# A change to a kernel

A Trainium2 kernel in raw Bass. Each change is traced through the code before it is run; then its result is given, and at the end why.

## The inputs

From the reference program:

~~~python
D_MODEL = 2048
BATCH = 1
SEQ = 512
DEPTH = 1
DEC_BATCH = 8
DEC_SEQ = 1
PAST_LEN = 2048
PAGE_SIZE = 128
MIX_WIDTH = D_MODEL
ATTN_WIDTH = MIX_WIDTH // 2
N_ATTN_HEADS = 8
DV = ATTN_WIDTH // N_ATTN_HEADS
DK = DV // 2
D_INNER = MIX_WIDTH - ATTN_WIDTH
SSM_HEADDIM = 64
N_SSM_HEADS = D_INNER // SSM_HEADDIM
N_GROUPS = 2
HEADS_PER_GROUP = N_SSM_HEADS // N_GROUPS
D_STATE = 128
CONV_W = 4
CONV_DIM = D_INNER + 2 * N_GROUPS * D_STATE
CHUNK = 128
Q_BLOCK = 128
D_FF = 4 * D_MODEL
PLE_DIM = 256
D_PROJ = 3 * ATTN_WIDTH + D_INNER + CONV_DIM + N_SSM_HEADS
NORM_EPS = 1e-6
SUBLN_EPS = 1e-5
kernel_name = "hymba_diffattn_ssd_step"
~~~

The reference program's inputs, by name, type and shape:

~~~text
x_prompt: float32 [1, 512, 2048]
x_sample: float32 [8, 1, 2048]
p_prompt: float32 [1, 1, 512, 256]
p_sample: float32 [1, 8, 1, 256]
cache_k: float32 [1, 160, 128, 8, 128]
cache_v: float32 [1, 160, 128, 8, 128]
page_table: int32 [8, 16]
state_ssm: float32 [1, 8, 16, 64, 128]
state_conv: float32 [1, 8, 3, 1536]
g_mix: float32 [1, 2048]
w_in: float32 [1, 2048, 5648]
lambda_q1: float32 [1, 64]
lambda_k1: float32 [1, 64]
lambda_q2: float32 [1, 64]
lambda_k2: float32 [1, 64]
w_subln: float32 [1, 128]
conv_w: float32 [1, 4, 1536]
conv_b: float32 [1, 1536]
dt_bias: float32 [1, 16]
a_log: float32 [1, 16]
d_skip: float32 [1, 16]
w_ssm_norm: float32 [1, 1024]
w_out: float32 [1, 2048, 2048]
g_ffn: float32 [1, 2048]
w_up: float32 [1, 2048, 8192]
w_down: float32 [1, 8192, 2048]
w_ple: float32 [1, 256, 2048]
w_ple_norm: float32 [1, 2048]
w_ple_gate: float32 [1, 2048, 2048]
g_final: float32 [2048]
~~~

## The kernel

This version passes the check below. Parts that the changes do not touch are left out, as marked.

~~~python
from contextlib import ExitStack
import concourse.bass as bass
from concourse import mybir
F32 = mybir.dt.float32
F32R = mybir.dt.float32r
I32 = mybir.dt.int32
ALU = mybir.AluOpType
ACT = mybir.ActivationFunctionType
AX = mybir.AxisListType.X
P = 128
D_MODEL = 2048
KT = D_MODEL // P
SEQ = 512
NB = 8
T = SEQ + NB
HALF = T // 2
QB = SEQ // P
PAST = 2048
PAGES = PAST // P
POOL = NB * PAGES + NB * PAGES // 4
AW = 1024
NH = 8
DK = 64
SCALE = DK ** -0.5
# ... lines 25 to 29 left out
CONV_DIM = 1536
CW = 4
CT = CONV_DIM // P
D_PROJ = 3 * AW + 1024 + CONV_DIM + NSH
D_FF = 4 * D_MODEL
CHUNKS = D_FF // 512
# ... lines 36 to 40 left out
TQ, TK, TV, TX = 0, 8, 16, 24
# ... lines 42 to 47 left out
SL_DT = 4 * 22
SL_OUT = SL_DT + 2
SL_MLP = SL_OUT + 32
SL_PLE = SL_MLP + 16 * CHUNKS
SL_GATE = SL_PLE + 8
SL_ALL = SL_GATE + 32
G_DT = 22
G_OUT = 23
G_MLP = G_OUT + 8
G_PLE = G_MLP + 10 * CHUNKS
G_GATE = G_PLE + 8
def at(c, k, i):
    return c if i is None else i * k + c
class Chain:
    def __init__(self, eng, sem):
        self.eng, self.sem, self.n = eng, sem, 0
# ... lines 64 to 67 left out
def build(nc, d, d_out):
    ctx = ExitStack()
    with ctx:
# ... lines 71 to 77 left out
        def sb(name, shape, dt, where, delta=0):
            return nc.alloc_sbuf_tensor_at(name, [P] + shape, dt, offset=off[where] + delta)[:]
        raw = sb("raw", [2, 1024], F32, "RAW")
        wh = sb("wh", [2, 1024], F32R, "WH")
        wl = sb("wl", [2, 1024], F32R, "WL")
        uh = sb("uh", [KT, T], F32R, "UH")
        ul = sb("ul", [KT, T], F32R, "UL")
        pj = sb("pj", [PT, T], F32, "PJ")
        G_MIX, G_FFN, G_PLN, G_SSM, G_SUB, G_CB = 0, 16, 32, 48, 56, 57
# ... lines 87 to 95 left out
        ident = const("ident", [P])
        ones = const("ones", [P])
        causal = const("causal", [P])
        rstd = const("rstd", [T])
        gcol = const("gcol", [G_CB + CT])
        cwcol = const("cwcol", [CW * CT])
        cst = const("cst", [CT, NB * 3])
        dtt = const("dtt", [T])
        lamc = const("lamc", [4, DK])
        lams = const("lams", [8])
        epsc = const("epsc", [2])
        ssx = const("ssx", [8])
        hcol = const("hcol", [4])
        rowm = const("rowm", [NB])
        nmx = const("nmx", [3, 2])
        sums = const("sums", [3, 2])
        ptab = const("ptab", [NB * PAGES], I32)
        rsum = const("rsum", [3, 2])
# ... lines 114 to 119 stand in the diff
        cstrow = sb("cstrow", [CONV_DIM], F32, "XX", 17408)
        kpage = sb("kpage", [4, AW], F32, "XX")
        sc = sb("sc", [NB, PAGES + 1, 16], F32, "XX", 16384)
        qbc = sb("qbc", [2, AW], F32, "XX", 25088)
        zst = sb("zst", [2, T], F32, "XX", 33280)
        qtok1 = sb("qtok1", [AW], F32, "XX", 33280)
        xsg = sb("xsg", [KT, NB], F32, "XX", 24576)
        vpage = [sb("vpage0", [4, AW], F32, "XX"), sb("vpage1", [4, AW], F32, "RAW")]
# ... lines 128 to 155 left out
            t = sb(name, shape, F32, "XX", mpos[0])
# ... lines 157 to 187 left out
        hT = pj[:, 0:KT, :]
        eT = pj[:, KT:2 * KT, :]
# ... lines 190 to 195 left out
        sq = sb("sq", [2, T], F32, "XX")
        tm = sb("tm", [2, T], F32, "XX", 4160)
# ... lines 198 to 203 left out
        ps = ctx.enter_context(nc.psum_tensor("ps", [P, 8, 512], F32))
        q_scr = nc.dram_tensor("q_scr", (NB, AW), F32, kind="Internal").ap()
        z_scr = nc.dram_tensor("z_scr", (8, P, T), F32, kind="Internal").ap()
        bc_scr = nc.dram_tensor("bc_scr", (NB, 4, NS), F32, kind="Internal").ap()
        names = {}
        def sem(name):
            names[name] = ctx.enter_context(nc.semaphore(name))
            return names[name]
        raw_landed = [sem("raw_landed0"), sem("raw_landed1")]
        hi_ready, lo_ready, w_used = sem("hi_ready"), sem("lo_ready"), sem("w_used")
# ... lines 214 to 222 stand in the diff
        s_qt, s_qtc, s_qscr, s_qbc = sem("q_turned"), sem("q_rows"), sem("q_stored"), sem("q_spread")
        s_pt = sem("page_table_landed")
        s_kp = [sem(f"k_landed{i}") for i in range(4)]
        s_km, s_kr = sem("k_multiplied"), sem("k_reduced")
        s_zst, s_zout = sem("z_staged"), sem("z_stored")
# ... lines 228 to 261 left out
        z_q, z_s, z_rt, z_o, z_h, z_l = (sem("gated_sq"), sem("gated_sum"), sem("gated_rms"),
                                        sem("gated_norm"), sem("mix_hi"), sem("mix_lo"))
        h_x, h_p, h_pt, h_pc = sem("x3_landed"), sem("p_landed"), sem("p_turned"), sem("p_hi")
        h_pl = sem("p_lo")
# ... lines 266 to 273 stand in the diff
        def y_quarter(u):
            q, r_ = u // 4, u % 4
            n = P if q < QB else NB
            dst = yt[:, q] if q < QB else ys[0:NB]
            c0, c1 = r_ * 512, (r_ + 1) * 512
            return ps[0:n, Y_BANKS[u % 7], :], dst[:, c0:c1], ssx[0:n, q:q + 1], gfin[0:n, c0:c1]
# ... lines 280 to 285 left out
        halves = lambda ap: ap.rearrange("p (h n) -> p h n", h=2)
        GB = [0, 4]
        def bank_view(g, m):
            b = GB[g % 2] + 2 * m
            return ps[:, b:b + 2, 0:HALF]
        def group_view(g):
            b = GB[g % 2]
            return ps[:, b:b + 4, 0:HALF].rearrange("p (m h) n -> p m h n", h=2)
        @block.sync
        def _(sp):
            for q in range(QB):
                sp.dma_start(xt[:, q, :], d["x_prompt"][0, q * P:(q + 1) * P, :]).then_inc(s_x, 16)
            sp.dma_start(xs[0:NB, :], d["x_sample"][:, 0, :]).then_inc(s_xs, 16)
            def load(src, c, per=0, i=None, elems=1024, k=4):
                sp.wait_ge(lo_ready, at(c + 1, per, i))
                dst = raw[:, c % 2, 0:elems].rearrange("p (k n) -> p k n", k=k)
# ... lines 302 to 383 left out
            src = d["state_ssm"][0].rearrange("b h p n -> (h p) b n")
            dst = d_out["ssm_sample"][0].rearrange("b h p n -> (h p) b n")
# ... lines 386 to 450 left out
        def _(act):
            A = act.activation
            chain = Chain(act, act_step)
            act.sem_inc(s_zout, 16)
            vec = lambda name: d[name][0].rearrange("(t p) -> t p", p=P)
            act.dma_start(grow[G_MIX:G_MIX + 16], vec("g_mix")).then_inc(s_small, 16)
            act.dma_start(grow[G_FFN:G_FFN + 16], vec("g_ffn")).then_inc(s_small, 16)
            act.dma_start(grow[G_PLN:G_PLN + 16], vec("w_ple_norm")).then_inc(s_small, 16)
            act.dma_start(grow[G_SSM:G_SSM + 8], vec("w_ssm_norm")).then_inc(s_small, 16)
            act.dma_start(grow[G_SUB:G_SUB + 1], vec("w_subln")).then_inc(s_small, 16)
            act.dma_start(grow[G_CB:G_CB + CT], vec("conv_b")).then_inc(s_small, 16)
            act.dma_start(cwrow[0:CW * CT], d["conv_w"][0].rearrange("j (t p) -> (j t) p", p=P))\
                .then_inc(s_small, 16)
            act.dma_start(cstrow[0:NB * 3], d["state_conv"][0].rearrange("b j n -> (b j) n"))\
# ... lines 465 to 518 stand in the diff
            A(vstok[0:NB, :].rearrange("p (b n) -> p b n", b=2), ps[0:NB, 6:8, :], ACT.Copy).then_inc(s_vso, 1)
            for t in range(NH):
                for tok, b, turned, done in ((ktok, 2 * t % 4, s_kt, s_kto), (vtok, (2 * t + 1) % 4, s_vt, s_vto)):
                    act.wait_ge(turned, t + 1)
                    A(tok[:, :, t * P:(t + 1) * P], ps[:, b, :].rearrange("p (q n) -> p q n", q=QB),
                      ACT.Copy).then_inc(done, 1)
# ... lines 525 to 529 left out
            A(sc, sc, ACT.Exp, scale=SCALE).then_inc(s_dex, 1)
            UN = NH * QB
            def a_exp(u):
                n = (u % QB + 1) * P
                act.wait_ge(a_nm, u + 1)
                for c in range(2):
                    A(se[:, u % 3, c, 0:n], se[:, u % 3, c, 0:n], ACT.Exp, bias=nmx[:, u % 3, c:c + 1],
                      scale=SCALE, accum_out=sums[:, u % 3, c:c + 1]).then_inc(a_e, 1)
# ... lines 538 to 555 left out
            def a_tap(j):
# ... lines 557 to 560 left out
                A(yb[:, j % 3, 0:SEQ], pj[:, TX + j, 0:SEQ], ACT.Identity,
                  bias=gcol[:, G_CB + j:G_CB + j + 1],
                  scale=cwcol[:, 3 * CT + j:3 * CT + j + 1]).then_inc(c_i, 1)
# ... lines 564 to 641 left out
            def gated_root(g):
                act.wait_ge(z_s, g + 1)
                A(halves(tmp[:, g]), ps[:, 2 * g:2 * g + 2, 0:HALF], ACT.Sqrt, bias=epsc[:, 0:1],
                  scale=1.0 / 512).then_inc(z_rt, 1)
# ... lines 646 to 655 left out
            act.wait_ge(n_o, NH + 1)
            for t in range(NH):
                A(uh[:, t], pj[:, TQ + t, :], ACT.Copy).then_inc(z_h, 1)
# ... lines 659 to 664 left out
            for t in range(8):
                act.wait_ge(z_o, t + 1)
                A(uh[:, 8 + t], pj[:, TY + t, :], ACT.Copy).then_inc(z_h, 1)
            for k in range(2):
                act.wait_ge(h_pt, k + 1)
                A(ph[:, k, 0:SEQ], ps[:, 2 * k, :], ACT.Copy).then_inc(h_pc, 1)
                A(ph[:, k, SEQ:T], ps[:, 2 * k + 1, 0:NB], ACT.Copy).then_inc(h_pc, 1)
            def square(c, per, i):
                act.wait_ge(h_e, at(c + 1, per, i))
# ... lines 674 to 687 stand in the diff
                    .then_inc(h_rt, 1)
            def hidden(c, per, i, slot, m):
                act.wait_ge(m_t, at(2 * (c + 1), 2 * per, i))
                act.wait_ge(m_l, at(c + 1, per, i))
                chain(A(sq, tm, ACT.Square))
                A(hh[:, slot, 2 * m:2 * m + 2], sq, ACT.Copy).then_inc(m_q, 1)
# ... lines 694 to 714 left out
            up(SL_PLE - 22, 2 * CHUNKS - 2, 0, 0, None, 1)
            down(SL_PLE - 14, 0, None)
            def h_split(j):
                act.wait_ge(group_free, G_PLE - 8 + j + 3)
                A(uh[:, 2 * j:2 * j + 2], hT[:, 2 * j:2 * j + 2], ACT.Copy).then_inc(s_uh, 1)
            act.wait_ge(w_used, SL_PLE - 16 + 2)
            for j in range(1, 8):
                hi(SL_PLE - 6 + j)
# ... lines 723 to 763 stand in the diff
              scale=1.0 / D_MODEL).then_inc(h_rt, 1)
            act.wait_ge(y_s, 2)
            for q in range(QB + 1):
                act.wait_ge(y_t, 4 * q + 1)
                src, dst, rms, _ = y_quarter(4 * q)
                A(dst, src, ACT.Copy, scale=rms).then_inc(y_c, 1)
        @block.gpsimd
        def _(pool):
            step = Chain(pool, pool_step)
            pool.sem_inc(s_km, 1)
# ... lines 774 to 780 left out
            pool.affine_select(out=rowm[0:NB], in_=rowm[0:NB], compare_op=ALU.not_equal, fill=0.0, base=0,
                               pattern=[[-1, NB]], channel_multiplier=1).then_inc(s_const, 1)
            pool.memset(ones, 1.0).then_inc(s_const, 1)
            pool.memset(epsc[:, 0:1], EPS).then_inc(s_const, 1)
            pool.memset(epsc[:, 1:2], EPS_SUB).then_inc(s_const, 1)
# ... lines 786 to 845 left out
            pool.wait_ge(z_l, KT)
            step(pool.memset(acc, 0.0))
            pool.sem_inc(h_a, 1)
            def add_squares(c, per, i):
                pool.wait_ge(h_q, at(c + 1, per, i))
                step(pool.tensor_tensor(acc, acc, sq[:, 0], ALU.add))
                ins = pool.tensor_tensor(acc, acc, sq[:, 1], ALU.add)
                ins.then_inc(h_a, 1)
                pool.wait_ge(h_a, at(c + 2, per, i))
            n0 = step.n
# ... lines 856 to 858 left out
            step.n = n0 + 8
            pool.wait_ge(h_rt, 1)
            step(pool.memset(acc, 0.0))
            n0 = step.n
            with pool.Fori(0, 8) as i:
                step.n = i * 1 + n0
                add_squares(8, 1, i)
            step.n = n0 + 8
# ... lines 867 to 877 stand in the diff
                _, dst, _, gain = y_quarter(4 * q)
                pool.tensor_tensor(dst, dst, gain, ALU.mult).then_inc(y_p, 1)
        @block.tensor
        def _(pe):
            pe.sem_inc(w_used, 2)
            pe.sem_inc(s_vu, 2)
# ... lines 884 to 915 stand in the diff
                s = c % 2
                n = len(kts)
                for x, (k, xh, xl) in enumerate(kts):
                    for m in range(ms):
                        a = k * kstep + m * mstep
                        h_, l_ = wh[:, s, a:a + P], wl[:, s, a:a + P]
                        st, en = first and x == 0, last and x == n - 1
                        for f in range(2):
                            mm(ps[:, bank + 2 * m + f, 0:HALF], h_, xh[:, f * HALF:(f + 1) * HALF],
                               start=st, stop=False)
                            mm(ps[:, bank + 2 * m + f, 0:HALF], h_, xl[:, f * HALF:(f + 1) * HALF],
                               start=False, stop=False)
                        for f in range(2):
                            z = mm(ps[:, bank + 2 * m + f, 0:HALF], l_, xh[:, f * HALF:(f + 1) * HALF],
                                   start=False, stop=en)
                z.then_inc(w_used, 1)
            def group(n, g, per_n, per_g, i):
                pe.wait_ge(group_free, at(g + 1, per_g, i))
# ... lines 934 to 950 stand in the diff
                     j == 0, j == 1, GB[G_DT % 2], P)
            pe.wait_ge(group_free, G_OUT + 2)
            for base_t, b, out in ((TK, 4, s_rt3), (TV, 6, s_rt3)):
                for t in range(NH):
                    last = pe.transpose(ps[0:NB, b + t // 4, t % 4 * P:(t % 4 + 1) * P],
                                        pj[:, base_t + t, SEQ:T], ident)
# ... lines 957 to 1168 left out
            def residual(g, m0):
                for m in range(2):
                    col = (2 * m0 + m) * P
                    b = GB[g % 2] + 2 * m
                    for q in range(QB):
                        x_ = xt3[:, q, col:col + P]
                        lo_c, hi_c = q * P, (q + 1) * P
# ... lines 1176 to 1213 left out
            for j in range(4):
                pe.wait_ge(s_ul, KT + 4 * (j + 1))
                slab(SL_MLP + j, 0, None, [(k, uh[:, 4 * j + k], ul[:, 4 * j + k]) for k in range(4)], 2,
                     j == 0, j == 3, GB[G_MLP % 2], 256)
            pe.wait_ge(h_a, 9)
# ... lines 1219 to 1231 left out
            for g in range(8):
                pe.wait_ge(group_free, G_PLE + g + 1)
                slab(SL_PLE + g, 0, None, [(k, ph[:, k], pl[:, k]) for k in range(2)], 2, True, True,
                     GB[(G_PLE + g) % 2], 256)
            pe.wait_ge(s_ul, 2 * KT + 8)
            group(SL_GATE, G_GATE, 0, 0, None)
            pe.wait_ge(h_a, 17)
# ... lines 1239 to 1247 stand in the diff
                    pe.wait_ge(x_h, 8)
                if u == 3:
                    pe.wait_ge(x_h, 9)
                if u == 4:
                    pe.wait_ge(group_free, G_GATE + 10)
                    pe.wait_ge(h_a, 25)
                    for q in range(QB):
                        mm(ps[:, 0, q:q + 1], acc[:, q * P:(q + 1) * P], ones[:, 0:1], start=True, stop=True)
                    mm(ps[0:NB, 0, QB:QB + 1], acc[:, SEQ:T], ones[:, 0:1], start=True, stop=True).then_inc(h_s, 1)
# ... lines 1257 to 1264 left out
                for k in range(4):
                    kt = 4 * r_ + k
                    rows = hT[:, kt, q * P:(q + 1) * P] if q < QB else hT[:, kt, SEQ:T]
                    last = pe.transpose(out[:, k * P:(k + 1) * P], rows, ident)
                last.then_inc(y_t, 1)
        @block.vector
        def _(dve):
            tt, stt_, ts = dve.tensor_tensor, dve.scalar_tensor_tensor, dve.tensor_scalar
# ... lines 1273 to 1313 stand in the diff
            dve.wait_ge(s_lame, 1)
# ... lines 1315 to 1368 stand in the diff
            dve.wait_ge(s_kso, 1)
            link(tt(qtok[0:NB, :], qtok[0:NB, :], kstok[0:NB, :], ALU.mult))
            link(dve.tensor_reduce(sn[0:NB, :], qtok[0:NB, :].rearrange("p (c n) -> p c n", n=DK), AX, ALU.add))
            dve.wait_ge(s_dc, 12)
            dve.wait_ge(s_kr, 4 + NB * PAGES)
            scf = sc.rearrange("p b g c -> p b (g c)")
            link(tt(scf[:, :, 0:256], scf[:, :, 0:256],
# ... lines 1376 to 1380 left out
            dve.tensor_reduce(dm(dmx), by_head, AX, ALU.max).then_inc(s_dv, 1)
            dve.wait_ge(s_dp, 1)
            link(dve.tensor_reduce(dm1, ps[:, 7, 0:P], AX, ALU.max))
            ts(ddiag, ident, dm1[:, 0:1], -1.0, ALU.mult, ALU.mult).then_inc(s_dv, 1)
            dve.wait_ge(s_dp, 2)
            nb = dm(ps[:, 4, 0:P]).unsqueeze(2).to_broadcast([P, NB, PAGES + 1, 16])
            tt(sc, sc, nb, ALU.add).then_inc(s_dv, 1)
            dve.wait_ge(s_dex, 1)
            dve.tensor_reduce(dm(dmx), by_head, AX, ALU.add).then_inc(s_dv, 1)
# ... lines 1390 to 1458 left out
            X, E, U, L, M = [v[0:NSH] for v in sp5]
# ... lines 1460 to 1552 left out
            for c in range(QB):
                src = ps[:, 2 * (c % 2):2 * (c % 2) + 2, :]
                dst = sall[:, c].rearrange("p (b n) -> p b n", b=2)
# ... lines 1556 to 1594 left out
            def mix_low(src, dst, k):
                dve.wait_ge(z_h, k + 1)
                tt(ul[:, dst], pj[:, src, :], uh[:, dst].bitcast(F32), ALU.subtract).then_inc(z_l, 1)
            def gated_norm(g):
                for t in range(4 * g, 4 * g + 4):
                    y_ = pj[:, TY + t, :]
                    stt_(y_, y_, gcol[:, G_SSM + t:G_SSM + t + 1], tmp[:, g], ALU.mult, ALU.mult).then_inc(z_o, 1)
# ... lines 1602 to 1611 left out
            link(dve.reciprocal(tmp[:, 1], tmp[:, 1]))
            gated_norm(1)
            for t in range(8):
                mix_low(TY + t, 8 + t, 8 + t)
            for k in range(2):
                dve.wait_ge(h_pc, 2 * k + 2)
# ... lines 1618 to 1635 stand in the diff
                for m in range(2):
                    stt_(halves(tm[:, m]), bank_view(g, m), 0.0, halves(rstd), ALU.max, ALU.mult)\
                        .then_inc(m_t, 1)
                dve.wait_ge(m_t, at(2 * c + 2, 2 * per_c, i))
                dve.sem_inc(group_free, 1)
# ... lines 1641 to 1654 left out
            def down_add(n, g, j, per_n, i):
                dve.wait_ge(w_used, at(n + j + 1, per_n, i))
                x_ = hT[:, 2 * j:2 * j + 2].rearrange("p m (h n) -> p m h n", h=2)
                tt(x_, x_, group_view(g + j), ALU.add).then_inc(group_free, 1)
# ... lines 1659 to 1674 left out
            def h_split(j):
                dve.wait_ge(s_uh, 2 * KT + j + 1)
                tt(ul[:, 2 * j:2 * j + 2], hT[:, 2 * j:2 * j + 2], uh[:, 2 * j:2 * j + 2].bitcast(F32),
                   ALU.subtract).then_inc(s_ul, 1)
            for j in range(8):
                down_add(SL_PLE - 6, g + 10, j, 0, None)
                if j < 7:
                    lo(SL_PLE - 6 + j + 1)
                if j:
# ... lines 1684 to 1726 stand in the diff
            dve.wait_ge(y_s, 2)
            dve.wait_ge(y_g, 16)
            for u in range(4 * (QB + 1)):
                if u % 4:
                    dve.wait_ge(y_t, u + 1)
                    src, dst, rms, gain = y_quarter(u)
                    stt_(dst, src, rms, gain, ALU.mult, ALU.mult).then_inc(y_d, 1)
# ... lines 1734 to 1757 left out
~~~

## The check

Each version is built for the chip and then run in the instruction-level simulator with its race detector on. The run must end, and the outputs must be finite and agree with the reference within bounds. A version can fail by a data race, a semaphore race, a deadlock, NaN or inf, wrong values, a read of memory that it has not written, or a refusal by the build. The simulator fills memory that was never written with NaN and refuses most reads of bytes that still belong to an earlier tile.

## Change 1, to the kernel above

~~~diff
--- before.py
+++ after.py
@@ -114,6 +114,7 @@
         xt = sb("xt", [QB, D_MODEL], F32, "PJ")
         xs = sb("xs", [D_MODEL], F32, "PJ", 32768)
         junk = sb("junk", [D_MODEL], F32, "XX")
+        junk2 = sb("junk2", [D_MODEL], F32, "XX", 25088)
         rdiag = sb("rdiag", [QB, P], F32, "XX", 8192)
         grow = sb("grow", [P], F32, "XX", 16384)
         cwrow = sb("cwrow", [P], F32, "XX", 16896)
@@ -214,9 +215,9 @@
         group_free = sem("group_free")
         dve_step, act_step, pool_step = sem("dve_step"), sem("act_step"), sem("pool_step")
         s_x = sem("x_landed")
-        s_xs, s_small = sem("xs_landed"), sem("small_landed")
+        s_xs, s_small, s_rest = sem("xs_landed"), sem("gains_landed"), sem("small_rest_landed")
         s_const, s_gt, s_gc = sem("consts_ready"), sem("gain_turned"), sem("gain_copied")
-        s_ss, s_rt = sem("squares_summed"), sem("rstd_by_token")
+        s_sq, s_ss, s_rt = sem("squares_of_vector"), sem("squares_summed"), sem("rstd_by_token")
         s_rb, s_rd = sem("rstd_spread"), sem("rstd_copied")
         s_xT, s_uh, s_ul = sem("x_turned"), sem("u_hi"), sem("u_lo")
         s_xsT, s_us = sem("xs_turned"), sem("us_done")
@@ -266,8 +267,9 @@
         h_e, h_q, h_a = sem("h_ready"), sem("sq_ready"), sem("sq_added")
         h_s, h_rt = sem("norm_sum"), sem("norm_root")
         m_t, m_q, m_l = sem("relu_scaled"), sem("hidden_hi"), sem("hidden_lo")
-        p_e = sem("e_ready")
-        x_e, x_r, x_m, x_h = sem("gate_sigmoid"), sem("gate_scaled"), sem("gate_times_e"), sem("h_final")
+        p_e, p_q = sem("e_ready"), sem("first_half_squared")
+        x_i, x_m = sem("e_rstd_ready"), sem("e_scaled")
+        x_e, x_r, x_h = sem("gate_sigmoid"), sem("gate_times_e"), sem("h_final")
         y_g, y_s, y_t, y_c = sem("gfin_landed"), sem("y_rstd"), sem("y_turned"), sem("y_copied_act")
         y_p, y_d = sem("y_gained_pool"), sem("y_copied_dve")
         Y_BANKS = (4, 5, 6, 7, 1, 2, 3)
@@ -465,54 +467,50 @@
                 .then_inc(s_small, 16)
             for n, name in enumerate(("dt_bias", "a_log", "d_skip")):
                 act.dma_start(hcol[0:NSH, (0, 1, 3)[n]:(0, 1, 3)[n] + 1],
-                              d[name][0].rearrange("(h o) -> h o", o=1)).then_inc(s_small, 16)
+                              d[name][0].rearrange("(h o) -> h o", o=1)).then_inc(s_rest, 16)
             for n, name in enumerate(("lambda_q1", "lambda_k1", "lambda_q2", "lambda_k2")):
-                act.dma_start(lamc[:, n, :], d[name][0:1, :].to_broadcast([P, DK])).then_inc(s_small, 16)
-            def hi(c, per=0, i=None):
+                act.dma_start(lamc[:, n, :], d[name][0:1, :].to_broadcast([P, DK])).then_inc(s_rest, 16)
+            def hi(c, per=0, i=None, elems=1024):
                 act.wait_ge(raw_landed[c % 2], at(16 * (c // 2 + 1), 8 * per, i))
                 act.wait_ge(w_used, at(c + 1, per, i))
-                A(wh[:, c % 2], raw[:, c % 2], ACT.Copy).then_inc(hi_ready, 1)
+                A(wh[:, c % 2, 0:elems], raw[:, c % 2, 0:elems], ACT.Copy).then_inc(hi_ready, 1)
             act.wait_ge(s_x, 16 * QB)
-            for q in range(QB):
+            for q in range(2):
                 chain(A(junk, xt[:, q, :], ACT.Square, accum_out=ssx[:, q:q + 1]))
-            act.wait_ge(s_xs, 16)
-            chain(A(junk[0:NB], xs[0:NB, :], ACT.Square, accum_out=ssx[0:NB, 4:5]))
-            act.wait_ge(s_const, 4)
-            A(ssx[:, 0:4], ssx[:, 0:4], ACT.Sqrt, bias=epsc[:, 0:1], scale=1.0 / D_MODEL).then_inc(s_ss, 1)
-            A(ssx[0:NB, 4:5], ssx[0:NB, 4:5], ACT.Sqrt, bias=epsc[0:NB, 0:1], scale=1.0 / D_MODEL)\
-                .then_inc(s_ss, 1)
             act.wait_ge(s_gc, 2)
             for k in range(KT):
+                if k == 8:
+                    act.wait_ge(s_xs, 16)
+                    chain(A(junk[0:NB], xs[0:NB, :], ACT.Square, accum_out=ssx[0:NB, 4:5]))
+                    act.wait_ge(s_const, 4)
+                    act.wait_ge(s_sq, 2)
+                    A(ssx[:, 0:4], ssx[:, 0:4], ACT.Sqrt, bias=epsc[:, 0:1], scale=1.0 / D_MODEL).then_inc(s_ss, 1)
+                    A(ssx[0:NB, 4:5], ssx[0:NB, 4:5], ACT.Sqrt, bias=epsc[0:NB, 0:1], scale=1.0 / D_MODEL)\
+                        .then_inc(s_ss, 1)
                 act.wait_ge(s_xT, k + 1)
-                A(uh[:, k, 0:SEQ], ps[:, k % 4, :], ACT.Copy, scale=gcol[:, G_MIX + k:G_MIX + k + 1])\
+                A(uh[:, k, 0:SEQ], ps[:, 4 + k % 4, :], ACT.Copy, scale=gcol[:, G_MIX + k:G_MIX + k + 1])\
                     .then_inc(s_uh, 1)
                 if k == 1:
                     hi(0)
                 if k == 3:
                     hi(1)
+                if k == 11:
+                    hi(2)
+            hi(3)
             act.wait_ge(s_lam, 2)
             A(lams[:, 0:2], lams[:, 0:2], ACT.Exp).then_inc(s_lame, 1)
-            def hi8(c, i):
-                for j in range(8):
-                    hi(c + j, 8, i)
-            with act.Fori(0, 2) as i:
-                hi8(2, i)
-            act.wait_ge(s_qt, 1)
-            A(qtok1[0:NB, :].rearrange("p (b n) -> p b n", b=2), ps[0:NB, 0:2, :], ACT.Copy)\
-                .then_inc(s_qtc, 1)
-            act.wait_ge(s_qtc, 1)
-            act.dma_start(q_scr, qtok1[0:NB, :]).then_inc(s_qscr, 16)
-            with act.Fori(0, 4) as i:
-                hi8(18, i)
-            with act.Fori(0, 2) as i:
-                for m in range(2):
-                    for j in range(4):
-                        hi(50 + 4 * m + j, 8, i)
-                    act.wait_ge(s_zst, at(m + 1, 2, i))
-                    act.dma_start(z_scr[bass.ds(at(2 * m, 4, i), 2)].rearrange("t p n -> p t n"), zst)\
-                        .then_inc(s_zout, 16)
-            with act.Fori(0, 3) as i:
-                hi8(66, i)
+            for c in range(4, 90):
+                hi(c)
+                if c == 18:
+                    act.wait_ge(s_qt, 1)
+                    A(qtok1[0:NB, :].rearrange("p (b n) -> p b n", b=2), ps[0:NB, 4:6, :], ACT.Copy)\
+                        .then_inc(s_qtc, 1)
+                    act.wait_ge(s_qtc, 1)
+                    act.dma_start(q_scr, qtok1[0:NB, :]).then_inc(s_qscr, 16)
+                if c in (53, 57, 61, 65):
+                    m = (c - 53) // 4
+                    act.wait_ge(s_zst, m + 1)
+                    act.dma_start(z_scr[2 * m:2 * m + 2].rearrange("t p n -> p t n"), zst).then_inc(s_zout, 16)
             act.wait_ge(s_rt3, 1)
             A(kstok[0:NB, :].rearrange("p (b n) -> p b n", b=2), ps[0:NB, 4:6, :], ACT.Copy).then_inc(s_kso, 1)
             act.wait_ge(s_rt3, 2)
@@ -674,14 +672,23 @@
                 act.wait_ge(h_a, at(c + 1, per, i))
                 src = hT[:, bass.ds(at(2 * c, 2 * per, i), 2), :] if i is not None else hT[:, 2 * c:2 * c + 2, :]
                 A(sq, src, ACT.Square).then_inc(h_q, 1)
-            with act.Fori(0, 8) as i:
+            def u_hi(k):
+                A(uh[:, k], hT[:, k], ACT.Copy, scale=gcol[:, G_FFN + k:G_FFN + k + 1]).then_inc(s_uh, 1)
+            for g in range(7):
                 for j in range(4):
-                    hi(SL_OUT + 2 + j, 4, i)
-                square(0, 1, i)
-            for k in range(KT):
-                if k == 0:
-                    act.wait_ge(w_used, SL_MLP + 2)
-                A(uh[:, k], hT[:, k], ACT.Copy, scale=gcol[:, G_FFN + k:G_FFN + k + 1]).then_inc(s_uh, 1)
+                    hi(SL_OUT + 2 + 4 * g + j)
+                square(g, 0, None)
+            for j in range(4):
+                hi(SL_OUT + 30 + j)
+                if j < 3:
+                    for k in range(4 * j, 4 * j + 4):
+                        u_hi(k)
+            u_hi(12)
+            u_hi(13)
+            act.wait_ge(h_e, 8)
+            u_hi(14)
+            u_hi(15)
+            square(7, 0, None)
             def root(n):
                 act.wait_ge(h_s, n)
                 A(halves(rstd), ps[:, 0:2, 0:HALF], ACT.Sqrt, bias=epsc[:, 0:1], scale=1.0 / D_MODEL)\
@@ -723,41 +730,38 @@
                 h_split(j - 1)
             h_split(7)
             for g in range(8):
-                hi(SL_PLE + 2 + g)
+                if g < 6:
+                    hi(SL_PLE + 2 + g, elems=512)
+                else:
+                    hi(SL_PLE + 2 + g)
                 act.wait_ge(w_used, SL_PLE + g + 3)
                 act.wait_ge(h_a, 8 + g + 1)
                 if g == 0:
                     act.wait_ge(m_l, 2 * CHUNKS + 1)
-                A(sq.rearrange("p m (h n) -> p m h n", h=2), group_view(G_PLE + g), ACT.Square).then_inc(h_q, 1)
-            def gate(c, per, i):
-                act.wait_ge(w_used, at(SL_GATE + 4 * (c + 1) + 2, 4 * per, i))
-                act.wait_ge(x_h, at(c + 1, per, i))
+                A(halves(sq[:, 0]), bank_view(G_PLE + g, 0), ACT.Square).then_inc(p_q, 1)
+                act.wait_ge(p_e, 2 * g + 1)
+                A(halves(sq[:, 1]), bank_view(G_PLE + g, 1), ACT.Square).then_inc(h_q, 1)
+            def gate(c):
+                act.wait_ge(w_used, SL_GATE + 4 * (c + 1) + 2)
+                act.wait_ge(x_h, c + 1)
                 A(tm.rearrange("p m (h n) -> p m h n", h=2), group_view(G_GATE + c), ACT.Sigmoid).then_inc(x_e, 1)
-                act.wait_ge(x_e, at(c + 1, per, i))
+                act.wait_ge(x_e, c + 1)
                 act.sem_inc(group_free, 1)
-            def gate_sq(c, per, i):
-                act.wait_ge(x_h, at(c + 2, per, i))
-                act.wait_ge(h_a, at(16 + c + 1, per, i))
-                src = hT[:, bass.ds(at(2 * c, 2 * per, i), 2), :] if i is not None else hT[:, 2 * c:2 * c + 2, :]
-                A(sq, src, ACT.Square).then_inc(h_q, 1)
+            def gate_sq(c):
+                act.wait_ge(x_h, c + 2)
+                act.wait_ge(h_a, 16 + c + 1)
+                A(sq, hT[:, 2 * c:2 * c + 2, :], ACT.Square).then_inc(h_q, 1)
             for j in range(4):
                 hi(SL_GATE + 2 + j)
             root(2)
             act.wait_ge(p_e, 16)
-            with act.Fori(0, 3) as i:
-                for m in range(2):
-                    gate(m, 2, i)
-                    for j in range(2):
-                        hi(SL_GATE + 6 + 4 * m + j, 8, i)
-                    gate_sq(m, 2, i)
-                    for j in range(2, 4):
-                        hi(SL_GATE + 6 + 4 * m + j, 8, i)
-            for m in range(2):
-                gate(6 + m, 0, None)
-                if m == 0:
-                    hi(SL_ALL - 2)
-                    hi(SL_ALL - 1)
-                gate_sq(6 + m, 0, None)
+            for c in range(8):
+                gate(c)
+                for j in range(4):
+                    if SL_GATE + 6 + 4 * c + j < SL_ALL:
+                        hi(SL_GATE + 6 + 4 * c + j)
+                    if j == 1:
+                        gate_sq(c)
             act.wait_ge(h_s, 3)
             A(ssx[:, 0:QB], ps[:, 0, 0:QB], ACT.Sqrt, bias=epsc[:, 0:1], scale=1.0 / D_MODEL).then_inc(h_rt, 1)
             A(ssx[0:NB, QB:QB + 1], ps[0:NB, 0, QB:QB + 1], ACT.Sqrt, bias=epsc[0:NB, 0:1],
@@ -867,11 +871,19 @@
             pool.wait_ge(h_rt, 2)
             step(pool.memset(acc, 0.0))
             n0 = step.n
-            with pool.Fori(0, 8) as i:
-                pool.wait_ge(x_r, at(1, 1, i))
-                pool.tensor_tensor(tm, tm, eT[:, bass.ds(i * 2, 2), :], ALU.mult).then_inc(x_m, 1)
-                step.n = i * 1 + n0
-                add_squares(16, 1, i)
+            pool.wait_ge(x_i, 1)
+            for c in range(8):
+                if c == 0:
+                    for e in range(2):
+                        pool.tensor_tensor(eT[:, 2 * e:2 * e + 2, :], eT[:, 2 * e:2 * e + 2, :],
+                                           rstd.unsqueeze(1).to_broadcast([P, 2, T]), ALU.mult).then_inc(x_m, 1)
+                elif c < 7:
+                    e = c + 1
+                    pool.tensor_tensor(eT[:, 2 * e:2 * e + 2, :], eT[:, 2 * e:2 * e + 2, :],
+                                       rstd.unsqueeze(1).to_broadcast([P, 2, T]), ALU.mult).then_inc(x_m, 1)
+                step.n = n0 + c
+                add_squares(16 + c, 0, None)
+            step.n = n0 + 8
             pool.wait_ge(y_g, 16)
             for q in range(QB + 1):
                 pool.wait_ge(y_c, q + 1)
@@ -884,32 +896,28 @@
             pe.sem_inc(group_free, 2)
             mm = pe.matmul
             pe.wait_ge(s_const, 4)
-            pe.wait_ge(s_small, 16 * 15)
-            pe.transpose(ps[:, 4, 0:G_CB + CT], grow[0:G_CB + CT, :], ident[0:G_CB + CT, 0:G_CB + CT]).then_inc(s_gt, 1)
-            pe.transpose(ps[:, 5, 0:48], cwrow[0:48, :], ident[0:48, 0:48]).then_inc(s_gt, 1)
+            pe.wait_ge(s_small, 16 * 8)
+            pe.transpose(ps[:, 0, 0:G_CB + CT], grow[0:G_CB + CT, :], ident[0:G_CB + CT, 0:G_CB + CT]).then_inc(s_gt, 1)
+            pe.transpose(ps[:, 1, 0:48], cwrow[0:48, :], ident[0:48, 0:48]).then_inc(s_gt, 1)
             for t in range(CT):
-                last = pe.transpose(ps[:, 6, 24 * t:24 * t + 24], cstrow[0:24, t * P:(t + 1) * P],
+                last = pe.transpose(ps[:, 2, 24 * t:24 * t + 24], cstrow[0:24, t * P:(t + 1) * P],
                                     ident[0:24, 0:24])
             last.then_inc(s_gt, 1)
             pe.wait_ge(s_xs, 16)
             for k in range(KT):
-                last = pe.transpose(ps[:, 7, 8 * k:8 * k + 8], xs[0:NB, k * P:(k + 1) * P],
+                last = pe.transpose(ps[:, 3, 8 * k:8 * k + 8], xs[0:NB, k * P:(k + 1) * P],
                                     ident[0:NB, 0:NB])
             last.then_inc(s_xsT, 1)
             pe.wait_ge(s_x, 16 * QB)
-            for k in range(KT):
+            def turn_x(k):
                 if k >= 4:
                     pe.wait_ge(s_ul, k - 3)
                 for q in range(QB):
-                    last = pe.transpose(ps[:, k % 4, q * P:(q + 1) * P], xt[:, q, k * P:(k + 1) * P], ident)
+                    last = pe.transpose(ps[:, 4 + k % 4, q * P:(q + 1) * P], xt[:, q, k * P:(k + 1) * P], ident)
                 last.then_inc(s_xT, 1)
+            for k in range(8):
+                turn_x(k)
             pe.wait_ge(s_gc, 4)
-            pe.wait_ge(s_rt, 5)
-            for q in range(QB):
-                mm(ps[:, 4, q * P:(q + 1) * P], ones, rdiag[:, q, :], start=True, stop=True)
-            mm(ps[:, 5, 0:NB], ones[0:NB, :], junk[0:NB, 0:NB], start=True, stop=True).then_inc(s_rb, 1)
-            pe.wait_ge(s_rd, 2)
-            pe.wait_ge(s_ul, KT)
             pe.wait_ge(s_us, 1)
             def slab(c, per, i, kts, ms, first, last, bank, kstep, mstep=P):
                 pe.wait_ge(lo_ready, at(c + 3, per, i))
@@ -934,17 +942,36 @@
                 for j in range(4):
                     slab(n + j, per_n, i, [(k, uh[:, 4 * j + k], ul[:, 4 * j + k]) for k in range(4)], 2,
                          j == 0, j == 3, GB[g % 2], 256)
-            with pe.Fori(0, 2) as i:
-                group(0, 0, 8, 2, i)
-                group(4, 1, 8, 2, i)
-            pe.wait_ge(group_free, 6)
-            for t in range(NH):
-                last = pe.transpose(ps[0:NB, t // 4, t % 4 * P:(t % 4 + 1) * P], pj[:, TQ + t, SEQ:T], ident)
-            last.then_inc(s_qt, 1)
+            pe.wait_ge(group_free, 1)
+            for j in range(4):
+                pe.wait_ge(s_ul, 4 * (j + 1))
+                slab(j, 0, None, [(k, uh[:, 4 * j + k], ul[:, 4 * j + k]) for k in range(4)], 2,
+                     j == 0, j == 3, GB[0], 256)
+                if j < 2:
+                    for k in range(8 + 4 * j, 12 + 4 * j):
+                        turn_x(k)
+                if j == 2:
+                    pe.wait_ge(s_rt, 5)
+                    pe.wait_ge(s_ul, KT)
+                    for q in range(QB):
+                        mm(ps[:, 4, q * P:(q + 1) * P], ones, rdiag[:, q, :], start=True, stop=True)
+                    mm(ps[:, 5, 0:NB], ones[0:NB, :], junk[0:NB, 0:NB], start=True, stop=True).then_inc(s_rb, 1)
+            pe.wait_ge(s_rd, 2)
+            for g in range(1, 4):
+                group(4 * g, g, 0, 0, None)
+            pe.wait_ge(group_free, 5)
+            for j in range(4):
+                slab(16 + j, 0, None, [(k, uh[:, 4 * j + k], ul[:, 4 * j + k]) for k in range(4)], 2,
+                     j == 0, j == 3, GB[0], 256)
+                if j == 0:
+                    pe.wait_ge(group_free, 6)
+                    for t in range(NH):
+                        last = pe.transpose(ps[0:NB, 4 + t // 4, t % 4 * P:(t % 4 + 1) * P],
+                                            pj[:, TQ + t, SEQ:T], ident)
+                    last.then_inc(s_qt, 1)
             pe.wait_ge(s_qtc, 1)
-            with pe.Fori(0, 9) as i:
-                group(16, 4, 8, 2, i)
-                group(20, 5, 8, 2, i)
+            for g in range(5, 22):
+                group(4 * g, g, 0, 0, None)
             pe.wait_ge(group_free, G_DT + 1)
             for j in range(2):
                 slab(SL_DT + j, 0, None, [(k, uh[:, 8 * j + k], ul[:, 8 * j + k]) for k in range(8)], 1,
@@ -1239,9 +1266,8 @@
             norm_sum(G_GATE + 2, 2)
             pe.wait_ge(h_rt, 2)
             group(SL_GATE + 4, G_GATE + 1, 0, 0, None)
-            with pe.Fori(0, 3) as i:
-                group(SL_GATE + 8, G_GATE + 2, 8, 2, i)
-                group(SL_GATE + 12, G_GATE + 3, 8, 2, i)
+            for g in range(2, 8):
+                group(SL_GATE + 4 * g, G_GATE + g, 0, 0, None)
             for u in range(4 * (QB + 1)):
                 if u == 0:
                     pe.wait_ge(group_free, G_GATE + 9)
@@ -1273,41 +1299,52 @@
             link = Chain(dve, dve_step)
             dve.sem_inc(lo_ready, 2)
             dve.sem_inc(s_kr, 4)
-            def lo(c, per=0, i=None):
+            def lo(c, per=0, i=None, elems=1024):
                 dve.wait_ge(hi_ready, at(c + 1, per, i))
-                tt(wl[:, c % 2], raw[:, c % 2], wh[:, c % 2].bitcast(F32), ALU.subtract).then_inc(lo_ready, 1)
+                tt(wl[:, c % 2, 0:elems], raw[:, c % 2, 0:elems], wh[:, c % 2, 0:elems].bitcast(F32),
+                   ALU.subtract).then_inc(lo_ready, 1)
             dve.wait_ge(s_gt, 3)
-            dve.tensor_copy(gcol, ps[:, 4, 0:G_CB + CT]).then_inc(s_gc, 1)
-            dve.tensor_copy(cwcol, ps[:, 5, 0:48]).then_inc(s_gc, 1)
-            dve.tensor_copy(cst, ps[:, 6, 0:288].rearrange("p (t n) -> p t n", t=CT)).then_inc(s_gc, 1)
+            dve.tensor_copy(gcol, ps[:, 0, 0:G_CB + CT]).then_inc(s_gc, 1)
+            dve.tensor_copy(cwcol, ps[:, 1, 0:48]).then_inc(s_gc, 1)
+            dve.tensor_copy(cst, ps[:, 2, 0:288].rearrange("p (t n) -> p t n", t=CT)).then_inc(s_gc, 1)
             dve.wait_ge(s_xsT, 1)
             dve.wait_ge(s_gc, 3)
-            xs_T = ps[:, 7, 0:P].rearrange("p (k n) -> p k n", k=KT)
+            xs_T = ps[:, 3, 0:P].rearrange("p (k n) -> p k n", k=KT)
             g_bcast = gcol[:, G_MIX:G_MIX + KT].unsqueeze(2).to_broadcast([P, KT, NB])
             link(tt(xsg, xs_T, g_bcast, ALU.mult))
             link(dve.tensor_copy(uh[:, :, SEQ:T], xsg))
             tt(ul[:, :, SEQ:T], xsg, uh[:, :, SEQ:T].bitcast(F32), ALU.subtract).then_inc(s_us, 1)
             ts(gcol[:, G_SUB:G_SUB + 1], gcol[:, G_SUB:G_SUB + 1], 1.0 - LAM_INIT, None, ALU.mult)\
                 .then_inc(s_gc, 1)
-            dve.wait_ge(s_ss, 2)
-            link(dve.reciprocal(ssx[:, 0:4], ssx[:, 0:4]))
-            link(dve.reciprocal(ssx[0:NB, 4:5], ssx[0:NB, 4:5]))
-            for q in range(QB):
-                ts(rdiag[:, q, :], ident, ssx[:, q:q + 1], None, ALU.mult).then_inc(s_rt, 1)
-            ts(junk[0:NB, 0:NB], ident[0:NB, 0:NB], ssx[0:NB, 4:5], None, ALU.mult).then_inc(s_rt, 1)
+            dve.wait_ge(s_x, 16 * QB)
+            for q in range(2, QB):
+                if q > 2:
+                    dve.wait_ge(s_sq, 1)
+                dve.tensor_tensor_reduce(junk2, xt[:, q, :], xt[:, q, :], 1.0, 0.0, ALU.mult, ALU.add,
+                                         ssx[:, q:q + 1]).then_inc(s_sq, 1)
             for k in range(KT):
                 dve.wait_ge(s_uh, k + 1)
-                stt_(ul[:, k, 0:SEQ], ps[:, k % 4, :], gcol[:, G_MIX + k:G_MIX + k + 1],
+                stt_(ul[:, k, 0:SEQ], ps[:, 4 + k % 4, :], gcol[:, G_MIX + k:G_MIX + k + 1],
                      uh[:, k, 0:SEQ].bitcast(F32), ALU.mult, ALU.subtract).then_inc(s_ul, 1)
                 if k == 2:
                     lo(0)
-                if k == 4:
+                if k == 3:
                     lo(1)
+                if k == 8:
+                    dve.wait_ge(s_ss, 2)
+                    link(dve.reciprocal(ssx[:, 0:4], ssx[:, 0:4]))
+                    link(dve.reciprocal(ssx[0:NB, 4:5], ssx[0:NB, 4:5]))
+                    for q in range(QB):
+                        ts(rdiag[:, q, :], ident, ssx[:, q:q + 1], None, ALU.mult).then_inc(s_rt, 1)
+                    ts(junk[0:NB, 0:NB], ident[0:NB, 0:NB], ssx[0:NB, 4:5], None, ALU.mult).then_inc(s_rt, 1)
+                if k == 11:
+                    lo(2)
+            lo(3)
             dve.wait_ge(s_rb, 1)
             dve.tensor_copy(rstd[:, 0:SEQ], ps[:, 4, :]).then_inc(s_rd, 1)
             dve.tensor_copy(rstd[:, SEQ:T], ps[:, 5, 0:NB]).then_inc(s_rd, 1)
             dve.wait_ge(s_rd, 2)
-            dve.wait_ge(s_small, 16 * 15)
+            dve.wait_ge(s_rest, 16 * 7)
             for n in range(2):
                 dve.tensor_tensor_reduce(lamc[:, 2 * n, :], lamc[:, 2 * n, :], lamc[:, 2 * n + 1, :], 1.0, 0.0,
                                          ALU.mult, ALU.add, lams[:, n:n + 1]).then_inc(s_lam, 1)
@@ -1315,54 +1352,36 @@
             link(tt(lams[:, 2:3], lams[:, 1:2], lams[:, 0:1], ALU.subtract))
             link(ts(lams[:, 3:4], lams[:, 2:3], -LAM_INIT, None, ALU.add))
             r_b = halves(rstd).unsqueeze(1).to_broadcast([P, 2, 2, HALF])
-            def evac(g, per, i, dst):
-                dve.wait_ge(w_used, at(4 * (g + 1) + 2, 4 * per, i))
+            def evac(g, dst):
+                dve.wait_ge(w_used, 4 * (g + 1) + 2)
                 tt(dst.rearrange("p m (h n) -> p m h n", h=2), group_view(g), r_b, ALU.mult)\
                     .then_inc(group_free, 1)
-            def keys(b0, i, j):
-                for pg in range(2 * j, 2 * j + 2):
-                    dve.wait_ge(s_km, at(16 * b0 + pg + 2, 16, i))
-                    dve.tensor_reduce(sc[:, bass.ds(at(b0, 1, i), 1), pg, :],
-                                      kpage[:, pg % 4].rearrange("p (c n) -> p c n", n=DK).unsqueeze(1),
-                                      AX, ALU.add).then_inc(s_kr, 1)
-            def tiles(c, k, i):
-                return pj[:, bass.ds(at(c, k, i), 2), :]
-            with dve.Fori(0, 2) as i:
-                for j in range(8):
-                    lo(2 + j, 8, i)
-                    if j % 4 == 3:
-                        evac(j // 4, 2, i, tiles(2 * (j // 4), 4, i))
-            with dve.Fori(0, 4) as i:
-                for j in range(8):
-                    lo(18 + j, 8, i)
-                    keys(0, i, j)
-                    if j % 4 == 3:
-                        evac(4 + j // 4, 2, i, tiles(8 + 2 * (j // 4), 4, i))
-            with dve.Fori(0, 2) as i:
-                for j in range(8):
-                    lo(50 + j, 8, i)
-                    keys(4, i, j)
-                    if j % 4 == 3:
-                        m = j // 4
-                        if m == 0:
-                            dve.wait_ge(s_zout, at(16, 32, i))
-                        else:
-                            dve.wait_ge(s_zout, at(32, 32, i))
-                        dve.wait_ge(w_used, at(4 * (12 + m + 1) + 2, 8, i))
-                        tt(zst.rearrange("p m (h n) -> p m h n", h=2), group_view(m), r_b, ALU.mult)\
+            def keys(pg):
+                dve.wait_ge(s_km, pg + 2)
+                dve.tensor_reduce(sc[:, pg // PAGES, pg % PAGES, :],
+                                  kpage[:, pg % 4].rearrange("p (c n) -> p c n", n=DK), AX, ALU.add)\
+                    .then_inc(s_kr, 1)
+            for c in range(88):
+                if c >= 2:
+                    lo(2 + c)
+                if 16 <= c < 80:
+                    keys(2 * (c - 16))
+                    keys(2 * (c - 16) + 1)
+                if c % 4 == 3:
+                    g = c // 4
+                    if g < 4:
+                        evac(g, pj[:, TQ + 2 * g:TQ + 2 * g + 2])
+                    elif g < 12:
+                        evac(g, pj[:, TK + 2 * (g - 4):TK + 2 * (g - 4) + 2])
+                    elif g < 16:
+                        dve.wait_ge(s_zout, 16 * (g - 11))
+                        dve.wait_ge(w_used, 4 * (g + 1) + 2)
+                        tt(zst.rearrange("p m (h n) -> p m h n", h=2), group_view(g), r_b, ALU.mult)\
                             .then_inc(s_zst, 1)
-                        dve.wait_ge(s_zst, at(m + 1, 2, i))
+                        dve.wait_ge(s_zst, g - 11)
                         dve.sem_inc(group_free, 1)
-            with dve.Fori(0, 2) as i:
-                for j in range(8):
-                    lo(66 + j, 8, i)
-                    keys(6, i, j)
-                    if j % 4 == 3:
-                        evac(16 + j // 4, 2, i, tiles(24 + 2 * (j // 4), 4, i))
-            for j in range(8):
-                lo(82 + j)
-                if j % 4 == 3:
-                    evac(20 + j // 4, 0, None, pj[:, 32 + 2 * (j // 4):34 + 2 * (j // 4), :])
+                    else:
+                        evac(g, pj[:, TX + 2 * (g - 16):TX + 2 * (g - 16) + 2])
             dve.wait_ge(w_used, SL_OUT + 2)
             tt(halves(dtt[0:NSH]), ps[0:NSH, 0:2, 0:HALF], halves(rstd[0:NSH]), ALU.mult).then_inc(group_free, 1)
             dve.wait_ge(s_qre, 16)
@@ -1618,18 +1637,23 @@
                 tt(pl[:, k, 0:SEQ], ps[:, 2 * k, :], ph[:, k, 0:SEQ].bitcast(F32), ALU.subtract).then_inc(h_pl, 1)
                 tt(pl[:, k, SEQ:T], ps[:, 2 * k + 1, 0:NB], ph[:, k, SEQ:T].bitcast(F32), ALU.subtract)\
                     .then_inc(h_pl, 1)
+            def u_lo(k):
+                dve.wait_ge(s_uh, KT + k + 1)
+                stt_(ul[:, k], hT[:, k], gcol[:, G_FFN + k:G_FFN + k + 1], uh[:, k].bitcast(F32),
+                     ALU.mult, ALU.subtract).then_inc(s_ul, 1)
             for g in range(8):
                 for j in range(4):
                     lo(SL_OUT + 2 + 4 * g + j)
+                    if g == 7 and j < 3:
+                        for k in range(4 * j, 4 * j + 4):
+                            u_lo(k)
                 dve.wait_ge(w_used, SL_OUT + 4 * (g + 1) + 2)
                 dve.tensor_copy(hT[:, 2 * g:2 * g + 2].rearrange("p m (h n) -> p m h n", h=2),
                                 group_view(G_OUT + g)).then_inc(h_e, 1)
                 dve.wait_ge(h_e, g + 1)
                 dve.sem_inc(group_free, 1)
-            for k in range(KT):
-                dve.wait_ge(s_uh, KT + k + 1)
-                stt_(ul[:, k], hT[:, k], gcol[:, G_FFN + k:G_FFN + k + 1], uh[:, k].bitcast(F32),
-                     ALU.mult, ALU.subtract).then_inc(s_ul, 1)
+            for k in range(12, KT):
+                u_lo(k)
             dve.sem_inc(m_l, 1)
             def relu(n, g, c, per_n, per_c, i):
                 dve.wait_ge(w_used, at(n, per_n, i))
@@ -1684,43 +1708,43 @@
                     h_split(j - 1)
             h_split(7)
             for g in range(8):
-                lo(SL_PLE + 2 + g)
-                dve.wait_ge(h_q, 8 + g + 1)
-                for m in range(2):
+                if g < 6:
+                    lo(SL_PLE + 2 + g, elems=512)
+                else:
+                    lo(SL_PLE + 2 + g)
+                dve.wait_ge(w_used, SL_PLE + g + 3)
+                for m in (1, 0):
+                    if m == 0:
+                        dve.wait_ge(p_q, g + 1)
                     k = 2 * g + m
                     ts(halves(eT[:, k]), bank_view(G_PLE + g, m), gcol[:, G_PLN + k:G_PLN + k + 1], None,
                        ALU.mult).then_inc(p_e, 1)
                 dve.wait_ge(p_e, 2 * (g + 1))
+                dve.wait_ge(h_q, 8 + g + 1)
                 dve.sem_inc(group_free, 1)
             lo(SL_GATE + 2)
             lo(SL_GATE + 3)
             dve.sem_inc(x_h, 1)
-            def gate_scale(c, per, i):
-                dve.wait_ge(x_e, at(c + 1, per, i))
-                tt(tm, tm, rstd.unsqueeze(1).to_broadcast([P, 2, T]), ALU.mult).then_inc(x_r, 1)
-            def gate_add(c, per, i):
-                dve.wait_ge(x_m, at(c + 1, per, i))
-                x_ = hT[:, bass.ds(at(2 * c, 2 * per, i), 2), :] if i is not None else hT[:, 2 * c:2 * c + 2, :]
-                tt(x_, x_, tm, ALU.add).then_inc(x_h, 1)
+            def gate_e(c):
+                dve.wait_ge(x_e, c + 1)
+                dve.wait_ge(x_m, c + 1)
+                tt(tm, tm, eT[:, 2 * c:2 * c + 2, :], ALU.mult).then_inc(x_r, 1)
+            def gate_add(c):
+                dve.wait_ge(x_r, c + 1)
+                tt(hT[:, 2 * c:2 * c + 2, :], hT[:, 2 * c:2 * c + 2, :], tm, ALU.add).then_inc(x_h, 1)
             lo(SL_GATE + 4)
             lo(SL_GATE + 5)
             dve.wait_ge(h_rt, 2)
-            link(dve.reciprocal(rstd, rstd))
-            with dve.Fori(0, 3) as i:
-                for m in range(2):
-                    lo(SL_GATE + 6 + 4 * m, 8, i)
-                    gate_scale(m, 2, i)
-                    lo(SL_GATE + 7 + 4 * m, 8, i)
-                    gate_add(m, 2, i)
-                    for j in range(2, 4):
-                        lo(SL_GATE + 6 + 4 * m + j, 8, i)
-            for m in range(2):
-                if m == 0:
-                    lo(SL_ALL - 2)
-                gate_scale(6 + m, 0, None)
-                if m == 0:
-                    lo(SL_ALL - 1)
-                gate_add(6 + m, 0, None)
+            dve.reciprocal(rstd, rstd).then_inc(x_i, 1)
+            for c in range(8):
+                lo_c = SL_GATE + 6 + 4 * c
+                if lo_c < SL_ALL:
+                    lo(lo_c)
+                gate_e(c)
+                gate_add(c)
+                for j in range(1, 4):
+                    if lo_c + j < SL_ALL:
+                        lo(lo_c + j)
             dve.wait_ge(h_rt, 4)
             dve.reciprocal(ssx[:, 0:QB], ssx[:, 0:QB]).then_inc(y_s, 1)
             dve.reciprocal(ssx[0:NB, QB:QB + 1], ssx[0:NB, QB:QB + 1]).then_inc(y_s, 1)
~~~

### Trace

1. Inventory, in diff order.
 - `junk2`: new SBUF at XX+25088.
 - Semaphores: `s_rest`, `s_sq`, `p_q`, `x_i` added; `x_m`, `x_r` change meaning.
 - ACT front: squares split with DVE, x turns in banks 4–7, `hi(2)` and `hi(3)` early, loops unrolled, q copy from banks 4–5.
 - ACT mixer output: `u_hi` interleaved with the last group.
 - ACT embedding and gate: 512-element splits, half squares, gate loop unrolled.
 - Pool: pre-scales `eT` by `rstd`.
 - PE: small turns in banks 0–3, `turn_x`, group 0 interleaved, q turn inside group 4, loops unrolled.
 - DVE: mirror of all this.

2. Small DMAs. `s_small` now counts six gain rows, `cwrow` and `cstrow`: 8 DMAs, and PE waits `16 * 8`. `s_rest` counts 3 `hcol` and 4 `lamc` loads: 7, and DVE waits `16 * 7`. Both printed waits for 15 are replaced. Closed.

3. `junk2` bytes: 25088 to 33280. `xsg` ends at 24576+512 = 25088 and `zst` starts at 33280. `qbc` has the same bytes, but its data come from `q_scr`, which follows DVE's evacuations, hence its use of `junk2`. The second reduce waits `s_sq` 1, so the two writes of `junk2` are ordered. The operator is the one used on `lamc`.

4. Squares. ACT writes ssx columns 0, 1 and 4 through `chain`; DVE writes 2 and 3. ACT's Sqrt waits `s_sq` 2. Could this block? DVE's reduces come before its k loop, and no wait ahead of them depends on ACT's Sqrt, so no. DVE's reciprocal at k=8 waits `s_ss` 2, which ACT issues before uh[8].

5. Startup dependencies. `turn_x(0..7)` needs `s_ul` up to 4. Slab 0 needs `s_ul` 4 and lo_ready 3: two initial plus `lo(0)` at k=2. Then `turn_x(8..11)`; slab 1 needs `s_ul` 8 and `lo(1)` at k=3. Is there a cycle through `hi(2)`? ACT at k=11 needs w_used 3, given by slab 0, and `turn_x(11)`, queued before slab 1. No cycle. `hi(3)` needs w_used 4, from slab 1. Slab 2 needs `lo(2)`, after k=11. The rstd matmuls then wait `s_rt` 5 and `s_ul` 16; slab 3 needs `lo(3)`, which DVE runs before waiting `s_rb`. It drains.

6. PSUM at the front. Banks 0–3 hold the small turns; PE waits `s_gc` 4 and `s_us` 1 before slab 0 writes there. Banks 4–7 rotate: PE waits `s_ul` k-3, ACT reads, then DVE reads after `s_uh` k+1. The rstd matmuls reuse 4 and 5 after `s_ul` 16, and group 1 starts after `s_rd` 2. `xt` shares PJ with `pj`; `evac(0)` waits w_used 6, after slab 3, and every turn is queued ahead of that slab. The Trainium skill says matmuls complete in program order, so this closes.

7. Group counts. group_free starts at 2; `evac(g)` makes it g+3. Groups 1, 2 and 3 need 2, 3 and 4. Group 4 waits 5 (evac 2, banks 0–3 free). After slab 16 PE waits 6: evac 3 is done, so TQ is complete and banks 4–7 are free for the q turn. ACT waits `s_qt` after `hi(18)`, which needs w_used 19, from slab 16. DVE meets `keys(0)` only after evac 3 and `lo(18)`. PE waits `s_qtc` before group 5 writes bank 4. Good.

8. Unrolled indices. DVE runs lo 0–3, then 2+c for c=2..87, that is 4..89; ACT runs hi 0..89. Keys run 0..127 for c=16..79, beside lo 18..81 as before. Destinations: g=0–3 tiles 0–7, g=4–11 tiles 8–23, g=16–21 tiles 24–35. z waits are 16, 32, 48, 64 with `s_zst` 1–4; the old loop gave the same. ACT stores after `hi(53)`, and evac 12 sits after `lo(53)`, so no block.

9. `kpage` shares bytes with `junk` and `rdiag`. Its loads are in lines left out. The printed consumers start beside `lo(18)`; the rstd matmul precedes `lo(4)`. Nothing printed breaks this.

10. `u_hi` early: does it overwrite uh still being multiplied? `hi(SL_OUT+30+j)` waits w_used SL_OUT+31+j, so slab SL_OUT+28+j, the last reader of uh and ul 4j..4j+3, is finished. j=0,1,2 release 0–11, and `hi(SL_OUT+33)` releases 12–15. hT 0–13 are covered by h_e 7 in `square(6)`; 14 and 15 wait h_e 8. DVE's `u_lo` waits `s_uh` KT+k+1. DVE at j=0 waits for ACT's u_hi 0–3, which follow `hi(SL_OUT+30)` directly. No deadlock.

11. Embedding. A slab with kstep 256, two k and two m reaches column 512, and g<6 covers SL_PLE+2..7; g=6, 7 are gate slabs, split whole. Bank order: ACT reads m=0 while DVE reads m=1. ACT's second square waits p_e 2g+1, and DVE's m=0 waits p_q g+1, so the banks never meet. Pool reads sq[:,0] on h_q alone; is the first square covered? The Trainium skill says the ScalarE queue is strict FIFO. The existing `s_uh` counts already take ACT increments in order, and h_q is raised by the later square. DVE waits h_q before group_free, so PE cannot overwrite a bank ACT still reads.

12. Gate. Pool waits `x_i`, which follows DVE's reciprocal and all 16 p_e increments. At c=0 it raises x_m to 2, c=1 to 3, c=6 to 8; DVE needs c+1. For `gate_e(2)`, x_m 3 follows add_squares(16), needing h_q 17 from `gate_sq(0)`, which needs x_h 2: already past. `gate(c)` rewrites tm after x_h c+1, that is after the previous add. `gate_add` waits x_r. Last trips: c=6 splits slabs 30 and 31, c=7 none; `gate_sq(7)` waits h_a 24 and Pool ends at 25, which PE awaits. `sigmoid * (e*rstd)` equals the old product up to rounding.

13. Weighing. No printed count, bank or byte range fails. The riskiest new access is `u_hi` over live uh, closed by the w_used wait inside `hi`; next is the half square, closed by p_e and p_q. The residue is unseen gates on the `kpage` loads. The forecast is a pass.

Verdict before the run: it passes the check (chance of passing: 82 in 100).

### Result

The version passed the check.

## Why change 1 passed

A near version failed with a data race:

~~~text
PsumBankConflict: PSUM bank conflict (core 0): DVE READ(ps) and the earlier Activation READ(ps) both use PSUM bank 4, partitions 0-31, and nothing orders them: the earlier instruction is Activation instruction #806 and engine DVE is only synchronized with Activation instructions through #805.
Prior Instruction I-4896 : ACT Activation wait:S[hidden_lo]>=33 out=[dt.float32@sq_152_set:[[1040, 128], [1, 1040]]] in=[dt.float32@ps_set+2048:[[4096, 128], [512, 4], [1, 260]], 0, 1, 0] func=ActivationFunctionType.Square  update:S[sq_ready]++1
[cut]
~~~

From that version to this one:

~~~diff
--- before.py
+++ after.py
@@ -268,5 +268,5 @@
         h_s, h_rt = sem("norm_sum"), sem("norm_root")
         m_t, m_q, m_l = sem("relu_scaled"), sem("hidden_hi"), sem("hidden_lo")
-        p_e = sem("e_ready")
+        p_e, p_q = sem("e_ready"), sem("first_half_squared")
         x_i, x_m = sem("e_rstd_ready"), sem("e_scaled")
         x_e, x_r, x_h = sem("gate_sigmoid"), sem("gate_times_e"), sem("h_final")
@@ -739,5 +739,7 @@
                 if g == 0:
                     act.wait_ge(m_l, 2 * CHUNKS + 1)
-                A(sq.rearrange("p m (h n) -> p m h n", h=2), group_view(G_PLE + g), ACT.Square).then_inc(h_q, 1)
+                A(halves(sq[:, 0]), bank_view(G_PLE + g, 0), ACT.Square).then_inc(p_q, 1)
+                act.wait_ge(p_e, 2 * g + 1)
+                A(halves(sq[:, 1]), bank_view(G_PLE + g, 1), ACT.Square).then_inc(h_q, 1)
             def gate(c):
                 act.wait_ge(w_used, SL_GATE + 4 * (c + 1) + 2)
@@ -1712,5 +1714,7 @@
                     lo(SL_PLE + 2 + g)
                 dve.wait_ge(w_used, SL_PLE + g + 3)
-                for m in range(2):
+                for m in (1, 0):
+                    if m == 0:
+                        dve.wait_ge(p_q, g + 1)
                     k = 2 * g + m
                     ts(halves(eT[:, k]), bank_view(G_PLE + g, m), gcol[:, G_PLN + k:G_PLN + k + 1], None,
~~~

The place that could most easily break is the embedding loop, where ScalarE squares a PSUM group that VectorE also copies into `eT`. In the kernel before the change `dve.wait_ge(h_q, 8 + g + 1)` stood ahead of both copies and kept the two readers apart. Here it stands after them, and VectorE starts on `dve.wait_ge(w_used, SL_PLE + g + 3)`.

The near version already started there but squared `group_view(G_PLE + g)`, four banks, in one instruction. Its message shows that read: offset 2048 with `[512, 4]` is banks 4 to 7, the wait `S[hidden_lo]>=33` is `2 * CHUNKS + 1` at g = 0, and VectorE's read of bank 4 was unordered with it.

Now each engine starts on its own bank pair: ScalarE on m = 0, VectorE on m = 1 by `for m in (1, 0):`. They swap only after `act.wait_ge(p_e, 2 * g + 1)` and `dve.wait_ge(p_q, g + 1)`. At g = 0 both thresholds are 1. Each engine issues the increment that the other waits for ahead of its own wait, so no cycle forms. The closing `h_q` wait keeps `group_free` behind the second square.

The deciding rule is in the message: two engines may not touch one bank and quadrant with nothing to order them, reads included; the Trainium skill's PSUM page gives the chip's side, that they may not do so at once.

On a chip. No chip run of this version is shown, and a pass in the simulator leaves that open.

The trace in hindsight. The forecast was right. Step 11 decided it: "the banks never meet" holds, since VectorE's m = 1 copy raises p_e to 2g+1 and ScalarE's first square raises p_q to g+1. Step 13 ranked `u_hi` first and the half squares second; the near version broke at the whole-group square that the half squares replaced. Step 9 rested on left-out page loads, as it said; under the checker the pass settles that doubt, and also the question in step 11 of Pool reading `sq[:,0]` after `h_q` alone.

To carry over. When a wait that kept two engines' PSUM reads apart is moved behind one of the reads, check bank by bank that a wait, direct or through other waits, still orders the later engine's read after the earlier one's; two engines' unordered reads of one bank and quadrant conflict as well.
